# A change to a kernel

A Trainium2 kernel in raw Bass. Each change is traced through the code before it is run; then its result is given, and at the end why.

## The inputs

From the reference program:

~~~python
D_MODEL = 1024
BATCH = 1
SEQ = 512
DEPTH = 1
DEC_BATCH = 8
DEC_SEQ = 8
PAST_LEN = 1024
PAGE_SIZE = 128
C_CONV = 512
CONV_K = 31
N_HEADS = 8
N_KV = 2
HEAD_DIM = 64
HPG = N_HEADS // N_KV
CMP_BLOCK = 32
CMP_STRIDE = 16
CMP_RATIO = CMP_BLOCK // CMP_STRIDE
SEL_BLOCK = 64
N_SEL = 16
WINDOW = 512
Q_BLOCK = 128
ROPE_THETA = 10000.0
FORCE_BONUS = 1000.0
NEG_INF = -1e30
N_GROUPS = 4
EXP_PER_GROUP = 8
N_EXPERTS = N_GROUPS * EXP_PER_GROUP
TOP_K_IN_GROUP = 2
D_EXPERT = 128
EPS = 1e-6
KV_W = N_KV * HEAD_DIM
IN_SPLITS = (2 * C_CONV, N_HEADS * HEAD_DIM, KV_W, KV_W, KV_W, KV_W, KV_W, KV_W, 3 * N_HEADS, 2 * D_MODEL)
IN_COLS = sum(IN_SPLITS)
kernel_name = 'hybrid_conformer_nsa_hmoe_step'
~~~

The reference program's inputs, by name, type and shape:

~~~text
x_prompt: float32 [1, 512, 1024]
x_sample: float32 [8, 8, 1024]
cache_k_cmp: float32 [1, 80, 128, 2, 64]
cache_v_cmp: float32 [1, 80, 128, 2, 64]
cache_k_sel: float32 [1, 80, 128, 2, 64]
cache_v_sel: float32 [1, 80, 128, 2, 64]
state_k_win: float32 [1, 8, 512, 2, 64]
state_v_win: float32 [1, 8, 512, 2, 64]
state_conv: float32 [1, 8, 30, 512]
page_table: int32 [8, 8]
g_mix: float32 [1, 1024]
w_in: float32 [1, 1024, 4376]
w_dw: float32 [1, 31, 512]
b_dw: float32 [1, 512]
conv_norm_g: float32 [1, 512]
conv_norm_b: float32 [1, 512]
w_conv_out: float32 [1, 512, 1024]
w_ck1: float32 [1, 32, 64, 64]
b_ck1: float32 [1, 64]
w_ck2: float32 [1, 64, 64]
w_cv1: float32 [1, 32, 64, 64]
b_cv1: float32 [1, 64]
w_cv2: float32 [1, 64, 64]
w_nsa_out: float32 [1, 512, 1024]
w_o: float32 [1, 1024, 1024]
g_ffn: float32 [1, 1024]
w_rg: float32 [1, 1024, 4]
b_rg: float32 [1, 4]
w_re: float32 [1, 1024, 32]
b_re: float32 [1, 32]
w_gate: float32 [1, 32, 1024, 128]
w_up: float32 [1, 32, 1024, 128]
w_down: float32 [1, 32, 128, 1024]
g_final: float32 [1024]
~~~

## The kernel

This version passes the check below. Parts that the changes do not touch are left out, as marked.

~~~python
from contextlib import ExitStack
import numpy as np
import concourse.bass as bass
from concourse import mybir
F32 = mybir.dt.float32
BF16 = mybir.dt.bfloat16
I32 = mybir.dt.int32
U16 = mybir.dt.uint16
U32 = mybir.dt.uint32
ALU = mybir.AluOpType
ACT = mybir.ActivationFunctionType
AX = mybir.AxisListType
P = 128
D = 1024
KD = D // P
# ... lines 16 to 83 left out
J_OUT = len(ORDER)
LATE = [("wo", 0), ("wo", 1), ("n2", 0), ("wo", 2), ("lg", 0), ("n2", 1), ("wo", 3), ("lg", 1), ("n2", 2), ("wo", 4), ("lg", 2), ("n2", 3),
        ("lg", 3), ("n2", 4), ("lg", 4)]
JOB.update({name: J_OUT + 2 * KD + n for n, name in enumerate(LATE)})
J_POS = J_OUT + 2 * KD + len(LATE)
J_INV = J_POS + 1
J_MOE = J_INV + 1
# ... lines 91 to 99 left out
def build(nc, a):
    o = a["outs"]
    with ExitStack() as ctx:
# ... lines 103 to 106 left out
        ps = ctx.enter_context(nc.psum_tensor("ps", [P, SLOTS, 1024], F32))
        def slot(j):
            return ps[:, home_of(j)[0], :]
# ... lines 110 to 121 left out
        def claim(pe, j, it=None, per=0, after=()):
            wants = [want(x, it, per, 1) for x in after]
            if home_of(j)[1]:
                wants.append(want(j, it, per, 0))
            highest(pe, emptied, wants)
# ... lines 127 to 165 left out
        ident = sb("ident", [P, P])
# ... lines 167 to 332 left out
        s_dve = sem("s_dve")
# ... lines 334 to 448 left out
        firsts, at = [(ident[:, :], a["c_ident"])], 0
# ... lines 450 to 485 left out
        def _(sp):
# ... lines 487 to 623 left out
            def freed(x, what):
                take(sp, J_MOE + 4 * ((x - HOMES_W) // 2) + what)
# ... lines 626 to 658 left out
            with sp.If(more < NE):
                for x in range(2 * NUSUAL, 2 * NPAIR):
                    _, e = over(x)
# ... lines 662 to 711 left out
        def _(pool):
# ... lines 713 to 863 left out
            def rows_out(p):
                result_of(pool, J_MOE + 4 * p + 2, J_MOE + 4 * p + 3)
                pool.indirect_dma_start(a["yscratch"][0:2 * T, :], bass.IndirectOffsetOnAxis(ap=slots_of[:, 1, blocks_of(p):blocks_of(p) + 1], axis=0), ye[p % 2], None,
                                        bounds_check=2 * T - 1, oob_is_err=False).then_inc(s_ye[p % 2], 16)
            def rows_of(p0, p1):
                for p in range(p0, min(p0 + 4, p1)):
                    if p >= 4:
                        take(pool, J_MOE + 4 * (p - 4))
                    rows_in(p)
                for p in range(p0, p1):
                    if p + 4 < p1:
                        take(pool, J_MOE + 4 * p)
# ... lines 876 to 883 left out
        def _(act):
# ... lines 885 to 1096 left out
            def activate(p):
                j = J_MOE + 4 * p
# ... lines 1099 to 1102 left out
            def results(p):
                j = J_MOE + 4 * p
# ... lines 1105 to 1133 left out
        def _(dve):
# ... lines 1135 to 1550 left out
            take(dve, J_POS)
            at, total = slot(J_POS)[:, 0:NT * NE], slot(J_POS)[:, 512:512 + NE]
# ... lines 1553 to 1557 left out
            give(V.tensor_tensor(at_place, jump, at, ALU.add), J_POS)
            result_of(dve, J_POS)
# ... lines 1560 to 1569 left out
            take(dve, J_INV)
            st.do(V.tensor_scalar(found[:, 0, :], slot(J_INV)[:, 0:NPAIR], 64.0, None, ALU.mult))
            give(V.tensor_tensor(found[:, 1, :], found[:, 0, :], slot(J_INV)[:, NPAIR:2 * NPAIR], ALU.add), J_INV)
            result_of(dve, J_INV)
# ... lines 1574 to 1598 left out
            def put_rows(p):
                j = J_MOE + 4 * p
# ... lines 1601 to 1603 left out
            def gate_up(p):
                j, s = J_MOE + 4 * p, p % 2
# ... lines 1606 to 1643 left out
        def _(pe):
            mm = nc.tensor.matmul
            tr = nc.tensor.transpose
            def project(j, weights, x, n_k):
                claim(pe, j)
# ... lines 1649 to 1654 left out
            fill(tr(slot(j)[:, 0:N_VEC], vec_rows[:, :], ident[0:N_VEC, 0:N_VEC]), j)
            def row_turned(i):
                j, n = JOB["norm", i], TS[i]
                pe.wait_ge(s_xs, i + 1)
                claim(pe, j)
                for k in range(KD):
                    last = tr(slot(j)[:, k * P:k * P + n], xs[0:n, i, k * P:(k + 1) * P], ident[0:n, 0:n])
                fill(last, j)
            def keys_values(i):
                j = JOB["kv", i]
                result_of(pe, JOB["norm", i])
                claim(pe, j)
# ... lines 1667 to 1690 left out
            claim(pe, j)
            for c in range(CC):
                for half in range(2):
                    at = (c // 2) * 512 + (c % 2) * 240 + half * 120
                    last = tr(slot(j)[:, at:at + 120], cst[0:120, half, c * P:(c + 1) * P], ident[0:120, 0:120])
            fill(last, j)
            j = JOB["wdw"]
            claim(pe, j)
            for c in range(CC):
                last = tr(slot(j)[:, c * TAPS:(c + 1) * TAPS], wdr[:, c * P:(c + 1) * P], ident[0:TAPS, 0:TAPS])
# ... lines 1701 to 1705 left out
            def keys_turned(s):
                j = JOB["kt", s]
                claim(pe, j)
                pe.wait_ge(s_rope, NT)
                for i in range(NT):
                    last = tr(slot(j)[:, i * P:i * P + TS[i]], rot[on(h, i), i, s, :], ident[on(h, i), on(h, i)])
                fill(last, j)
            def raw_turned(n, *us):
                for u in us:
# ... lines 1715 to 1718 left out
                    claim(pe, j)
                    for k in range(KD):
                        last = tr(slot(j)[:, k * P:(k + 1) * P], raw[r % 2][:, (u % 2) * KD + k, :], ident[:, :])
                    fill(last, j)
            def own_turned(n):
# ... lines 1724 to 1726 left out
                claim(pe, j)
                for k in range(16):
                    last = tr(slot(j)[:, k * STR_P:(k + 1) * STR_P], src[0:STR_P, k, :], ident[0:STR_P, 0:STR_P])
                fill(last, j)
            def compress_first(n):
# ... lines 1732 to 1734 left out
                claim(pe, j)
# ... lines 1736 to 1740 left out
                claim(pe, j)
# ... lines 1742 to 1748 left out
            def rotated(c):
                j = JOB["rope", c]
                result_of(pe, JOB["q", c])
                claim(pe, j)
# ... lines 1753 to 1773 left out
            claim(pe, j)
            for c in range(CC):
                result_of(pe, JOB["ga", c])
            for c in range(CC):
                tr(slot(j)[0:PAD, c * P:(c + 1) * P], aP[:, c, SEQ:SEQ + PAD], ident[:, :])
                last = tr(slot(j)[0:NS_TOK, C + c * P:C + (c + 1) * P], anew[:, c, :], ident[:, :])
# ... lines 1780 to 1788 left out
            claim(pe, j)
# ... lines 1790 to 1806 left out
            claim(pe, j)
# ... lines 1808 to 1812 left out
            claim(pe, j)
# ... lines 1814 to 1827 left out
            def merge_gates(*ns):
                for n in ns:
                    j = JOB["mg", n]
                    claim(pe, j)
# ... lines 1832 to 1846 left out
            def turns(u):
                x = unit[u]
                for g in range(NKV):
# ... lines 1850 to 1852 left out
                    for n in range(x.n_br * x.nb):
                        last = tr(turned[g][:, n * P:(n + 1) * P], x.prob[:, g, n * P:(n + 1) * P], ident[:, :])
# ... lines 1855 to 1876 left out
            def cmp_turns(c):
                pe.wait_ge(s_cnorm, c + 1)
                for qt in range(QT):
                    last = tr(cbank[0:2 * STR_P, qt * P:(qt + 1) * P], Pc[c % 2][:, qt * NKV:(qt + 1) * NKV, :].rearrange("p g k -> p (g k)"), ident[:, :])
# ... lines 1881 to 1906 left out
            def keys(pair, *ns):
                for n in ns:
                    j = JOB["keys", pair, n]
                    pe.wait_ge(*((s_kin[n], 32 * (pair + 1)) if n < 2 else (s_kw, 32 * (pair + 1))))
                    claim(pe, j)
                    for p in range(NPG):
                        src = kraw[n][:, p, :] if n < 2 else kwraw[:, p // WB, p % WB, :]
                        last = tr(slot(j)[:, p * P:(p + 1) * P], src, ident[:, :])
                    fill(last, j)
            def over_channels(j, x):
                claim(pe, j)
# ... lines 1918 to 1921 left out
            def small_scores(pair):
# ... lines 1923 to 1925 left out
                claim(pe, j)
# ... lines 1927 to 1937 left out
            def cmp_turned(pair):
                j = JOB["pcn", pair]
                pe.wait_ge(s_pcn, pair + 1)
                claim(pe, j)
                fill(tr(slot(j)[:, 0:P], pcn, ident[:, :]), j)
            def importance(pair):
                j = JOB["imp", pair]
                result_of(pe, JOB["pcn", pair])
                claim(pe, j)
                fill(mm(slot(j)[:, 0:NSELB], pcT[0:NCS, :], ovl[0:NCS, :], start=True, stop=True), j)
            def over_heads(pair):
                j = JOB["head", pair]
                result_of(pe, JOB["imp", pair])
                claim(pe, j)
                fill(mm(slot(j)[:, 0:NSELB], hsum[:, :], imp[pair % 2][:, 0, :], start=True, stop=True), j)
            def outputs_turned(pair):
                j = JOB["turn", pair]
                result_of(pe, JOB["out", pair])
                claim(pe, j)
                fill(tr(slot(j)[:, 0:P], osb, ident[:, :]), j)
            def sample_pair(pair):
# ... lines 1959 to 1961 left out
                claim(pe, j)
# ... lines 1963 to 1974 left out
                claim(pe, j)
                for n in range(8):
                    last = tr(slot(j)[:, n * P:(n + 1) * P], x[:, n * P:(n + 1) * P], ident[:, :])
                fill(last, j)
                j = JOB["pt2", pair]
                claim(pe, j)
                for n in range(4):
                    tr(slot(j)[:, n * P:(n + 1) * P], x[:, (8 + n) * P:(9 + n) * P], ident[:, :])
                for n in range(2):
                    tr(slot(j)[0:DS, 512 + n * P:512 + (n + 1) * P], x[:, CMP0 - 2 * DS + n * DS:CMP0 - DS + n * DS], ident[:, :])
                fill(tr(slot(j)[0:NCS, 768:896], x[:, CMP0:PW], ident[:, :]), j)
# ... lines 1986 to 1990 left out
                for b in range(2):
                    pe.wait_ge(s_vin[b], 32 * (pair + 1))
                j = JOB["out", pair]
                claim(pe, j)
                rows_b = [slice(b * 64, b * 64 + 64) for b in range(2)]
                O = [slot(j)[r, 0:P] for r in rows_b]
                for n in range(8):
                    if n == 4:
                        result_of(pe, JOB["pt", pair])
                    for b in range(2):
                        mm(O[b], PTs[:, n, rows_b[b]], vsel[b][:, n, :], start=n == 0, stop=False, skip_group_check=True)
                result_of(pe, JOB["pt2", pair])
                for n in range(WB):
                    for b in range(2):
                        mm(O[b], PTs[:, 8 + n, rows_b[b]], vwin[:, b, n, :], start=False, stop=False, skip_group_check=True)
                for n in range(2):
                    for b in range(2):
                        mm(O[b], PTn[0:DS, n, rows_b[b]], vst[0:DS, b, n, :], start=False, stop=False, skip_group_check=True)
                for b in range(2):
                    last = mm(O[b], PTn[0:NCS, 2, rows_b[b]], vst[0:NCS, b, 2, :], start=False, stop=True, skip_group_check=True)
                fill(last, j)
                if more:
                    importance(pair + 1)
                    over_heads(pair + 1)
            keys(0, 0, 1)
            merge_gates(0, 1, 2, 3)
            conv_done(pe)
            over_channels(JOB["mean"], cv)
            merge_gates(4, 5, 6, 7)
            keys(0, 2)
            merge_gates(8, 9)
            pe.wait_ge(s_sqd, CC)
            over_channels(JOB["var"], sq)
            merge_gates(*range(10, 22))
            small_scores(0)
            merge_gates(22, 23)
            cmp_turned(0)
            merge_gates(24)
            importance(0)
            merge_gates(25)
            over_heads(0)
            merge_gates(26)
            for pair in range(PAIRS):
                sample_pair(pair)
            outputs_turned(PAIRS - 1)
            pe.wait_ge(s_silc, CC)
            pe.wait_ge(s_wout, 16 * (1 + 2 * HPG))
            result_of(pe, J_OUT - 2, J_OUT - 1)
            pe.wait_ge(s_oT, HPG)
            for m in range(KD):
                mc = slice(m * P, (m + 1) * P)
                project(J_OUT + 2 * m, lambda k: wco[:, k, mc], cv, CC)
                project(J_OUT + 2 * m + 1, lambda k: wno[k][:, mc], oT, HPG)
            pe.wait_ge(s_wo, 16)
            pe.wait_ge(s_merged, KD)
            def merged_out(i):
                j = JOB["wo", i]
                claim(pe, j)
                if i < QT:
                    for lo in (0, 512):
                        for k in range(KD):
                            last = mm(slot(j)[:, lo:lo + 512], xT[:, k, i * P:(i + 1) * P], wo[:, k, lo:lo + 512], start=k == 0, stop=k == KD - 1)
                else:
                    for k in range(KD):
                        for b in range(2):
                            last = mm(slot(j)[b * NS_TOK:(b + 1) * NS_TOK, b * 512:(b + 1) * 512], xT[:, k, SEQ:T], wo[:, k, b * 512:(b + 1) * 512],
                                      start=k == 0, stop=k == KD - 1)
                fill(last, j)
            def normed_turned(i):
                j, n = JOB["n2", i], TS[i]
                pe.wait_ge(s_xs, NT + i + 1)
                claim(pe, j)
                for k in range(KD):
                    last = tr(slot(j)[:, k * P:k * P + n], xs2[0:n, i, k * P:(k + 1) * P], ident[0:n, 0:n])
                fill(last, j)
            def logits(i):
                j, n = JOB["lg", i], TS[i]
                result_of(pe, JOB["n2", i])
                pe.wait_ge(s_wr, 16 * 6)
                claim(pe, j)
# ... lines 2071 to 2076 stand in the diff
            for i in range(2, NT):
# ... lines 2078 to 2094 stand in the diff
                r = on(h, x % NT)
                for half in range(2):
                    last = mm(slot(J_INV)[half * BR:(half + 1) * BR, 0:2 * NPAIR].rearrange("p (c a) -> p c a", c=2), in_row[r, x, :],
                              codes[r, x, :, :].rearrange("p c (a b) -> p c a b", b=2)[:, :, :, half], start=x == 0, stop=x == 2 * NT - 1)
            fill(last, J_INV)
            def turn(p):
                j = J_MOE + 4 * p
                pe.wait_ge(s_xe[p % 4], 16 * (p // 4 + 1))
                claim(pe, j)
                for k in range(KD):
                    last = tr(slot(j)[:, k * P:(k + 1) * P], xe[p % 4].rearrange("c (p k) -> c p k", k=KD)[:, :, k], ident[:, :])
                fill(last, j)
            def gates_ups(p):
                j = J_MOE + 4 * p
                claim(pe, j + 1, after=(j,))
                for x in (2 * p, 2 * p + 1):
                    pe.wait_ge(s_we[x % HOMES_W], 32 * (x // HOMES_W + 1))
                for k in range(KD):
                    for u in range(2):
                        last = mm(slot(j + 1)[u * BR:(u + 1) * BR, 0:2 * F], xeT[p % 2][:, k, u * BR:(u + 1) * BR], wgu[(2 * p + u) % HOMES_W][:, :, k, :],
                                  start=k == 0, stop=k == KD - 1)
                fill(last, j + 1)
            def hidden(p):
                pe.wait_ge(s_hid, p + 1)
                tr(slot(J_MOE + 4 * p + 1)[:, 512:512 + P], hid[p % 2], ident[:, :]).then_inc(s_hidT, 1)
            def downs(p):
                j = J_MOE + 4 * p
                for half in range(2):
                    claim(pe, j + 2 + half, after=(j + 1,) if half == 0 else ())
                    if half == 0:
                        for x in (2 * p, 2 * p + 1):
                            pe.wait_ge(s_wd[x % HOMES_W], 16 * (x // HOMES_W + 1))
                    for u in range(2):
# ... lines 2128 to 2133 stand in the diff
                for p in range(p0, p1):
                    gates_ups(p)
                    if p > p0:
                        downs(p - 1)
                    hidden(p)
                    if p + 2 < p1:
                        turn(p + 2)
                downs(p1 - 1)
            experts(0, NUSUAL)
            pe.wait_ge(s_eid, 2)
            more = more_blocks(pe)
            with pe.If(more < NE):
                experts(NUSUAL, NPAIR)
WEIGHTS = ("x_prompt x_sample cache_k_cmp cache_v_cmp cache_k_sel cache_v_sel state_k_win state_v_win state_conv page_table g_mix "
           "w_in w_dw b_dw conv_norm_g conv_norm_b w_conv_out w_ck1 b_ck1 w_ck2 w_cv1 b_cv1 w_cv2 w_nsa_out w_o g_ffn w_rg b_rg "
           "w_re b_re w_gate w_up w_down g_final").split()
KVP, KVS = (1, 1, SEQ, NKV, HD), (1, DB, DS, NKV, HD)
OUTS = [("y_prompt", (1, SEQ, D)), ("y_sample", (DB, DS, D)),
        ("k_cmp_p", KVP), ("v_cmp_p", KVP), ("k_sel_p", KVP), ("v_sel_p", KVP), ("k_win_p", KVP), ("v_win_p", KVP), ("conv_p", (1, 1, PAD, C)),
        ("k_cmp_s", KVS), ("v_cmp_s", KVS), ("k_sel_s", KVS), ("v_sel_s", KVS),
        ("k_win_s", (1, DB, WIN, NKV, HD)), ("v_win_s", (1, DB, WIN, NKV, HD)), ("conv_s", (1, DB, PAD, C))]
def constants():
    f = np.float32
    def bf16(x):
        return (np.ascontiguousarray(x, f).view(np.uint32) >> 16).astype(np.uint16)
    pos = np.concatenate([np.arange(SEQ), np.tile(PAST + np.arange(DS), DB)]).astype(f)
    inv = (f(10000.0) ** (-np.arange(HD // 2, dtype=f) * f(2.0) / f(HD))).astype(f)
    ang = (pos[:, None] * inv[None, :]).astype(f)
    cos, sin = np.cos(ang).astype(f), np.sin(ang).astype(f)
    def by_row(x):
        full = np.zeros((NT * P, 32), f)
        full[:T] = x
        return np.ascontiguousarray(full.reshape(NT, P, 32).transpose(1, 0, 2))
    q = np.arange(P)
    t = np.arange(SEQ)
    n = np.arange(32)
    cmask = np.where(n[None, :] * 16 + 31 <= t[:, None], 0.0, NEG).reshape(QT, P, 32).transpose(1, 0, 2)
    row_t = q % DS
    j8 = np.arange(DS)
    rmask = np.stack([np.where(j8[None, :] <= row_t[:, None], NEG, 0.0), np.where(j8[None, :] <= row_t[:, None], 0.0, NEG)], 1)
    perm = np.zeros((P, P), f)
    for b in range(P):
        e = b % HD
        if e < 32:
            perm[b + 32, b] = -1.0
        else:
            perm[b - 32, b] = 1.0
    seq, g, tt = q // 64, q % 64 // 32, q % DS
    hs = ((seq[:, None] == seq) & (g[:, None] == g) & (tt[:, None] == tt)).astype(f)
    i, j = np.arange(HD)[:, None], np.arange(NSELB)[None, :]
    ov = ((i * 16 < (j + 1) * SELB) & (i * 16 + 32 > j * SELB)).astype(f)
    bonus = np.zeros((P, NSELB), f)
    bonus[:, [0, NSELB - 2, NSELB - 1]] = 1000.0
    return {
        "c_ident": np.eye(P, dtype=f), "c_identb": bf16(np.eye(P)),
        "c_causal": bf16(np.where(q[None, :] <= q[:, None], 0.0, NEG)), "c_cmask": bf16(cmask),
        "c_rmask": bf16(rmask), "c_perm": perm, "c_hsum": hs, "c_ovl": ov,
        "c_jidx": np.tile(np.arange(1, NSELB + 1, dtype=f), (P, 1)), "c_bonus": bonus,
        "c_anyok": (q >= 31).astype(f)[:, None], "c_ones": np.full((P, P), 1.0 / C, f), "c_pmod": np.stack([q % 8, q % 32, q < HD, q >= HD], 1).astype(f), "c_mhalf": np.full((P, 8), -0.5, f),
        "c_cosT": np.ascontiguousarray(np.tile(cos.T, (4, 1))), "c_sinT": np.ascontiguousarray(np.tile(sin.T, (4, 1))),
        "c_cosR": by_row(cos), "c_sinR": by_row(sin),
        "c_idx": np.concatenate([np.arange(NG, 0, -1), np.arange(EPG, 0, -1), BR * np.arange(NE),
                                 np.arange(N_OVER), BR * np.arange(1, MAX_OVER + 1)]).astype(f)[None, :],
        "c_tri": np.where(q[:, None] < q[None, :], 1.0 / C, 0.0).astype(f), "c_zero": np.zeros((1, D), f),
    }
def kernel(**inputs):
    import concourse.bacc as bacc
    from concourse.bass_utils import run_bass_kernel_spmd
    nc = bacc.Bacc("TRN2", target_bir_lowering=False, num_devices=1)
    arrays, args = {}, {}
    for name, x in list((n, np.ascontiguousarray(inputs[n])) for n in WEIGHTS) + list(constants().items()):
        arrays[name] = x
        args[name] = nc.dram_tensor(name, x.shape, mybir.dt.from_np(x.dtype), kind="ExternalInput").ap()
    for name in ("xscratch", "yscratch"):
        args[name] = nc.dram_tensor(name, (NBLK * BR, D), F32).ap()
    args["gscratch"] = nc.dram_tensor("gscratch", (NS_TOK, 3 * NH), F32).ap()
    args["outs"] = {name: nc.dram_tensor("out_" + name, shape, F32, kind="ExternalOutput").ap() for name, shape in OUTS}
    build(nc, args)
    r = run_bass_kernel_spmd(nc, [arrays], core_ids=[0])
    return tuple(r.results[0]["out_" + name] for name, _ in OUTS)
~~~

## The check

Each version is built for the chip and then run in the instruction-level simulator with its race detector on. The run must end, and the outputs must be finite and agree with the reference within bounds. A version can fail by a data race, a semaphore race, a deadlock, NaN or inf, wrong values, a read of memory that it has not written, or a refusal by the build. The simulator fills memory that was never written with NaN and refuses most reads of bytes that still belong to an earlier tile.

## Change 1, to the kernel above

~~~diff
--- before.py
+++ after.py
@@ -2071,6 +2071,9 @@
                 for k in range(KD):
                     last = mm(slot(j)[0:n, 0:NR], xT[:, k, i * P:i * P + n], wr[:, k, :], start=k == 0, stop=k == KD - 1)
                 fill(last, j)
+            def busy(n):
+                for _ in range(n):
+                    tr(slot(J_POS)[:, 640:640 + P], ident[:, :], ident[:, :])
             merged_out(0)
             merged_out(1)
             normed_turned(0)
@@ -2078,17 +2081,21 @@
                 merged_out(i)
                 logits(i - 2)
                 normed_turned(i - 1)
+            claim(pe, J_POS)
+            busy(8)
             logits(3)
             normed_turned(4)
+            busy(8)
             logits(4)
             pe.wait_ge(s_chosen, QT)
-            claim(pe, J_POS)
             at = slot(J_POS)
             mm(at[:, 0:NT * NE], ones_b, so_far[:, 0:NT * NE], start=True, stop=False, skip_group_check=True)
             mm(at[:, 0:QT * NE], tri_b, chosen[:, 0:QT * NE], start=False, stop=True, skip_group_check=True)
+            busy(16)
             pe.wait_ge(s_chosen, NT)
             mm(at[:, QT * NE:NT * NE], tri_b[0:NS_TOK, :], chosen[0:NS_TOK, QT * NE:], start=False, stop=True, skip_group_check=True)
             fill(mm(at[:, 512:512 + NE], ones_b, so_far[:, NT * NE:], start=True, stop=True), J_POS)
+            busy(36)
             pe.wait_ge(s_onehot, 3)
             claim(pe, J_INV)
             for x in range(2 * NT):
@@ -2128,6 +2135,7 @@
                         last = mm(slot(j + 2 + half)[u * BR:(u + 1) * BR, 0:512], hidT[p % 2][:, u * BR:(u + 1) * BR],
                                   wdn[(2 * p + u) % HOMES_W][:, half * 512:(half + 1) * 512], start=True, stop=True)
                     fill(last, j + 2 + half)
+            busy(52)
             def experts(p0, p1):
                 for p in (p0, p0 + 1):
                     turn(p)
~~~

### Trace

1. Hunks in order.
   - Hunk 1 adds `busy(n)`: n fp32 transposes of `ident` into `slot(J_POS)[:, 640:768]`.
   - Hunk 2 moves `claim(pe, J_POS)` ahead of `logits(3)`. It adds `busy(8)` twice, `busy(16)` between the position matmuls, and `busy(36)` after the `fill` of J_POS.
   - Hunk 3 adds `busy(52)` before `def experts`, traced after the J_INV fill. No semaphore increment is added.

2. Geometry. `ps` is `[P, SLOTS, 1024]` in F32, so a slot is 4096 bytes per partition, two banks of 512 columns. The position sums `at[:, 0:NT * NE]` take columns 0 to 159, the first bank. `at[:, 512:512 + NE]` takes columns 512 to 543, the second bank. `busy` writes columns 640 to 767: no byte in common with the totals, but the same second bank and, at 128 output partitions, all four quadrants.

3. Are the operands legal? `ident` is `sb("ident", [P, P])`, used with F32 PSUM outputs elsewhere. Output width is 128 columns inside one bank, and the transpose is 128 by 128. `ident` was already read by many earlier transposes on this queue. Legal and written.

4. Can the early claim block for ever? The tail of `LATE` is wo4, lg2, n2-3, lg3, n2-4, lg4, then J_POS. PSUM holds at most four slots of this size. If the homes rotate over four, the previous occupant is J_POS - 4, which is n2-3. Loop trip i = 4 issues `merged_out(4)`, `logits(2)`, `normed_turned(3)`, so n2-3 is filled before the claim. Its emptying would not need a later PE job. `home_of` is left out, so the rotation itself is not visible; nothing printed shows a cycle.

5. Do lg3, n2-4 and lg4 collide with the claimed slot? Under the same rotation they sit in the other three slots. Their claims remain in place. `busy(8)` before `logits(3)` and before `logits(4)` writes a slot already claimed by PE, with no reader yet.

6. Does `busy` upset accumulation? The first matmul on columns 0:160 has `start=True`, then `start=False` matmuls continue it in the first bank. `busy(16)` falls between them, but a transpose clears bits only over its own 2 KiB bank, the second. The total matmul then starts afresh with `start=True, stop=True` at column 512. `busy(36)` may clear bits there, yet clearing leaves data, and nothing accumulates on the total later. The values survive.

7. Who reads the second bank after the fill? `fill(mm(at[:, 512:512 + NE], ...), J_POS)` signals DVE. DVE runs `take(dve, J_POS)` and sets `at, total = slot(J_POS)[:, 0:NT * NE], slot(J_POS)[:, 512:512 + NE]`. The arithmetic on `total` is in lines left out, but the name is bound for a read before `give(V.tensor_tensor(at_place, jump, at, ALU.add), J_POS)`, which hands the slot back.

8. Is `busy(36)` ordered after that hand-back? The next PE lines after the fill are the 36 transposes, then `pe.wait_ge(s_onehot, 3)` and `claim(pe, J_INV)`. Both waits come behind the transposes. Once the fill increments, DVE may read columns 512:544 while PE writes 640:768. The Trainium skill's PSUM page says that two engines on one bank and quadrant at once raise a collision even at disjoint columns, with wrong read data. PE queue order settles only PE writes; nothing holds DVE back until they finish, and nothing holds PE until DVE's read is done. The 36 transposes follow the fill directly, so the overlap is expected in practice too.

9. Does `busy(52)` add another? It follows the J_INV matmuls, which follow `s_onehot` reaching 3. Those one-hot operands plausibly come from `at_place`, after DVE has left J_POS; the producing lines are left out. The later occupant of the slot is claimed and written by PE afterwards, in queue order. J_INV's reader uses a different slot under the rotation. This place looks quiet.

10. Compare `hidden(p)`: it writes column 512 onward while gate and up occupy 0:256, separate banks. `busy` lacks that separation against `total`.

11. Weighing: the first fault met is `busy(36)` against DVE's read of `total`, an unordered pair in one bank. Values, bits and slot order otherwise hold. The remaining doubt is whether disjoint columns in one bank are reported; the check counts a PSUM bank conflict as a data race, so that report is forecast.

Verdict before the run: it fails with a data race (chance of passing: 20 in 100).

### Result

The version failed with a data race.

~~~text
PsumBankConflict: PSUM bank conflict (core 0): DVE READ(ps) and the earlier PE WRITE(ps) both use PSUM bank 5, partitions 0-31, and nothing orders them: the earlier instruction is PE instruction #2072 and engine DVE is only synchronized with PE instructions through #2053.
Prior Instruction I-6713 :  PE Matmult out=[dt.float32@ps_set+2688:[[4096, 128], [1, 128]]] in=[dt.float32@ident_set:[[128, 128], [1, 128]], dt.float32@ident_set:[[128, 128], [1, 128]]] start_tensor_calc=True stop_tensor_calc=True is_transpose=True tile_size=(128, 128) tile_position=(0, 0) 
Current Instruction I-3722 : DVE TensorScalarPtr wait:S[filled2]>=47 out=[dt.int32@mgT_set+3660:[[9216, 128], [1, 32]]] in=[dt.float32@ps_set+2560:[[4096, 128], [1, 32]], -1, 0] op0=AluOpType.add reverse0=False op1=AluOpType.max reverse1=False apply_transpose=False is_tensor_scalar_addr=False is_scalar_tensor_tensor=False is_tensor_tensor_scan=False negate_second_output=False  update:S[s_dve]++1
~~~

## Trying a fix

Step 8 found this fault. PE #2072, writing ps+2688 (slot 2, column 640), is a `busy(36)` transpose; DVE's wait on filled2 covers PE only through #2053, while it reads `total` at ps+2560 in bank 5. The filler needs a claimed bank without a reader: J_INV's second.

~~~diff
--- before.py
+++ after.py
@@ -2072,7 +2072,7 @@
                     last = mm(slot(j)[0:n, 0:NR], xT[:, k, i * P:i * P + n], wr[:, k, :], start=k == 0, stop=k == KD - 1)
                 fill(last, j)
-            def busy(n):
+            def busy(n, j=J_POS):
                 for _ in range(n):
-                    tr(slot(J_POS)[:, 640:640 + P], ident[:, :], ident[:, :])
+                    tr(slot(j)[:, 640:640 + P], ident[:, :], ident[:, :])
             merged_out(0)
             merged_out(1)
@@ -2096,7 +2096,7 @@
             mm(at[:, QT * NE:NT * NE], tri_b[0:NS_TOK, :], chosen[0:NS_TOK, QT * NE:], start=False, stop=True, skip_group_check=True)
             fill(mm(at[:, 512:512 + NE], ones_b, so_far[:, NT * NE:], start=True, stop=True), J_POS)
-            busy(36)
+            claim(pe, J_INV)
+            busy(36, J_INV)
             pe.wait_ge(s_onehot, 3)
-            claim(pe, J_INV)
             for x in range(2 * NT):
                 r = on(h, x % NT)
@@ -2136,5 +2136,5 @@
                                   wdn[(2 * p + u) % HOMES_W][:, half * 512:(half + 1) * 512], start=True, stop=True)
                     fill(last, j + 2 + half)
-            busy(52)
+            busy(52, J_INV)
             def experts(p0, p1):
                 for p in (p0, p0 + 1):
~~~

After its fill, J_POS gets no more filler. The J_INV claim frees the whole slot first; its sums and DVE's printed reads stay in columns 0 to 2 * NPAIR, the other bank, so `busy(52)` fits there as well. The earlier claim could block only if the previous occupant's release needed the J_INV matmuls, which is unlikely since its fill is already issued. Left-out readers and the hidden slot rotation remain a modest risk. Chance of passing: 88 in 100.

The patched version passed the check.

The pass confirms that the conflict is gone and that the earlier J_INV claim does not block; the patched version was not run on a chip. It cures the fault and keeps all the filler. `busy(36, J_INV)` now comes after that claim. That J_INV's second bank has no reader rests partly on left-out lines. Moving `busy(52)` was not tested alone, so its need is not proven. The printed code shows no other place to mend.

## Why change 1 failed

The Trainium skill's PSUM page gives the rule: two engines on one bank and quadrant at once collide even at disjoint columns, raise an error, and reads return wrong data. Before the change, PE wrote nothing more into the J_POS slot after its `fill` until a later `claim` of that slot, which waits for the reader's release. An overlap would harm a chip too (not run).

The trace in hindsight. The forecast was right, and step 8 decided it. Step 7 took the read of `total` from a bound name because the arithmetic was left out; the DVE instruction at `ps_set+2560` confirms it. The doubt in step 11, whether disjoint columns of one bank are reported, is settled: 2560 to 2591 against 2688 to 2815 was refused. Steps 4, 5 and 9 rest on an assumed rotation of four slots, and step 9 also on left-out producers of the one-hot operands. The pass shows that the early J_POS claim of step 4 does not block. It does not test step 9's view, since the failing run stopped at the conflict and the patched version moves `busy(52)` to J_INV.

To carry over. When filler PE work is added after the increment that hands a PSUM slot to another engine, compare banks and quadrants rather than columns. Where they meet, look for a wait that holds one of the two accesses until the other is done, whether it is the filler or the other engine's access that waits.
